# Two-layer attention, convolution and memory trunk for two token groups

A Trainium2 kernel in Tile, and a series of changes to it. Each change is traced through the code, then its result is given.

The kernel runs two layers over token groups "p" (1024 rows) and "s" (512 rows): input projections, windowed, full, differential and memory attention, a short convolution, and an output projection with residual. Matmul operands are split into a rounded `hi` part and a remainder `lo`, and TensorE accumulates the products in PSUM, with VectorE, ScalarE and GpSimd doing the splits, softmaxes and gating. Intermediate results go to DRAM tiles in `S`, while on-chip tiles come from rings keyed by tag (`act`, `bw`, `stk`, `d`, `s` and others), each with a fixed number of slots. Deferred work sits in two Python lists: `TAIL`, the transposes and stores of finished heads, and `BG`, the normalisation steps and some rope tables; `mid()` issues entries of them inside a matmul group. Semaphore waits derived from the traced order of reads and writes order the engines, and `in_order` is given the tiles of each ring.

## The inputs

The reference program's inputs, by name, type and shape:

~~~text
x_prompt: float32 [1, 1024, 1024]
x_sample: float32 [1, 512, 1024]
mem_prompt: float32 [1, 256, 1024]
mem_sample: float32 [1, 256, 1024]
norm_g: float32 [2, 1024]
w_in: float32 [2, 1024, 3840]
w_out: float32 [2, 1280, 1024]
mem_norm_g: float32 [2, 1024]
w_mem_kv: float32 [2, 1024, 512]
mem_qk_g: float32 [2, 2, 64]
conv_w: float32 [1, 3, 512]
swa_qk_g: float32 [1, 2, 64]
swa_sink: float32 [1, 8]
ax_qk_g: float32 [1, 2, 64]
diff_qk_g: float32 [1, 2, 64]
diff_lambda: float32 [1, 4, 64]
diff_subln_g: float32 [1, 128]
~~~

## The kernel

This version passes the check below. Parts that the changes do not touch are left out, as marked.

~~~python
import math
from contextlib import ExitStack
import concourse.bass as bass
import concourse.tile as tile
from concourse import mybir
from concourse._compat import with_exitstack
from concourse.masks import make_identity
F32 = mybir.dt.float32
F32R = mybir.dt.float32r
ACTF = mybir.ActivationFunctionType
ALU = mybir.AluOpType
AXL = mybir.AxisListType
PSUM = bass.MemoryType.PSUM
DRAM = bass.MemoryType.DRAM
D = 1024
KT = D // 128
HD = 64
WINDOW = 128
GRID_W = 64
EPS = 1e-6
NEG = -1e30
TMAX = 1024
GROUPS = {"p": 1024, "s": 512}
# ... lines 24 to 32 left out
CHUNKS = [L0_CHUNKS, L1_CHUNKS]
BUF_TABLE = {
# ... lines 35 to 38 left out
TABS = ["swa_q", "swa_k", "ax_q", "ax_k", "diff_q", "diff_k"]
def in_order(tc, chains):
# ... lines 41 to 47 left out
    for tiles in chains.values():
        prev = None
        for _, ins in sorted((first[t.tensor.name] for t in tiles), key=lambda x: x[0]):
            if prev is not None and prev is not ins:
                tc.add_manual_dep(
# ... lines 53 to 58 left out
def trunk_kernel(ctx: ExitStack, tc: tile.TileContext, a: dict, dbg=None):
    nc = tc.nc
    const = ctx.enter_context(tc.tile_pool(name="const", bufs=1))
    sb = ctx.enter_context(tc.tile_pool(name="sb", bufs=1))
    dr = ctx.enter_context(tc.tile_pool(name="dr", bufs=1, space=DRAM))
    psum = ctx.enter_context(tc.tile_pool(name="psum", bufs=1, space=PSUM))
    BUFS = dict(BUF_TABLE)
    chains = {}
    def ring(pool, shape, dt, tag, nm, stream=""):
        t = pool.tile(shape, dt, tag=tag, name=nm, bufs=BUFS[tag])
        chains.setdefault((tag, stream), []).append(t)
        return t
    def bw(nm):
        return ring(sb, [128, 512], F32, "bw", nm)
    def aw(nm):
        return ring(sb, [128, 512], F32, "aw", nm)
    def et(nm):
        return ring(sb, [128, 1024], F32, "e", nm)
    def small(n, nm):
        return sb.tile([128, n], F32, tag="sm", name=nm, bufs=BUFS["sm"])
    def smalla(n, nm):
        return ring(sb, [128, n], F32, nm, nm)
    def tabt(n, nm):
        return ring(sb, [128, 256], F32, "tb", nm)[:, 0:n]
    def f32(ap):
        return ap.bitcast(F32)
    def dma(out, in_):
        nc.sync.dma_start(
            out=f32(out) if out.dtype == F32R else out, in_=f32(in_) if in_.dtype == F32R else in_
        )
    ident_r = const.tile([128, 128], F32R, name="ident_r")
# ... lines 90 to 93 left out
    mhalf = const.tile([128, 16], F32, name="mhalf")
    nc.vector.memset(mhalf, -0.5)
    ones = const.tile([128, 2], F32, name="ones")
    nc.vector.memset(ones, 1.0)
    wmask = const.tile([128, 2, 128], F32, name="wmask")
    nsink = const.tile([128, 8], F32, name="nsink")
    convw = const.tile([128, 4, 3], F32, name="convw")
    mg = const.tile([128, 2, 2, HD], F32, name="mg")
    gsub = const.tile([128, 1], F32, name="gsub")
    lamb = const.tile([128, 1], F32, name="lamb")
    lam_init = 0.8 - 0.6 * math.exp(-0.3 * 1)
    CW = const.tile([128, 4, 3], F32, name="convw_half")
# ... lines 106 to 124 left out
    def rope_table(nm):
        i = TABS.index(nm)
        g2 = tabt(2 * HD, "g2").rearrange("p (a d) -> p a d", a=2)
        nc.sync.dma_start(out=g2, in_=a["rope_g"][i].partition_broadcast(128))
        cs = ring(sb, [128, 1024], F32, "xh", "cs").rearrange("p (t a d) -> p t a d", t=8, a=2)
        nc.sync.dma_start(out=cs, in_=a["rope"][1 if nm.startswith("ax") else 0])
        nc.gpsimd.tensor_tensor(
            out=cs, in0=cs, in1=g2.unsqueeze(1).to_broadcast([128, 8, 2, HD]), op=ALU.mult
        )
        tab[nm] = dr.tile([128, 8, 2, HD], F32, name=f"tab_{nm}")
        nc.sync.dma_start(out=tab[nm], in_=cs)
    S = {}
    for g, T in GROUPS.items():
        for l in range(2):
            hq = {0: [("q", 0), ("q", 1), ("mq", 0)], 1: [("q", 0), ("q", 1), ("dq", 0), ("dq", 1), ("dk", 0), ("dk", 1), ("mq", 0)]}[l]
            for k in hq:
                S[g, l, *k] = dr.tile([128, 4, T], F32R, name=f"st_{g}{l}{k[0]}{k[1]}")
            S[g, l, "k", 0] = dr.tile([128, 2, T], F32R, name=f"st_{g}{l}k")
            S[g, l, "v", 0] = dr.tile([128, 2, T // 128, 128], F32R, name=f"v_{g}{l}")
            S[g, l, "mk", 0] = dr.tile([128, 4, 256], F32R, name=f"mk_{g}{l}")
            S[g, l, "mv", 0] = dr.tile([128, 4, 2, 128], F32R, name=f"mv_{g}{l}")
            if l:
                for i in range(2):
                    S[g, l, "dv", i] = dr.tile([128, 2, T // 128, 256], F32R, name=f"dv_{g}{l}{i}")
            S[g, l, "zg"] = dr.tile([128, 10, T], F32, name=f"zg_{g}{l}")
            S[g, l, "y"] = dr.tile([128, 10, T], F32, name=f"y_{g}{l}")
        S[g, "x1"] = dr.tile([T, D], F32, name=f"x1_{g}")
        for l in range(2):
            S[g, l, "h"] = dr.tile([128, KT, T], F32, name=f"h_{g}{l}")
    S["m", 1, "h"] = dr.tile([128, KT, 512], F32, name="h_m1")
    def split(out_hi, out_lo, src, lo_eng):
        nc.scalar.copy(out=out_hi, in_=src)
        lo_eng.tensor_tensor(out=out_lo, in0=src, in1=f32(out_hi), op=ALU.subtract)
    def first(f):
        def g(*args, **kw):
            with tc.high_priority():
                return f(*args, **kw)
        return g
    @first
    def load_w(src, n_pairs):
        hi, lo = [], []
        for kp in range(n_pairs):
            lo_ = ring(sb, [128, 2, 256], F32R, "wlo", "wlo")
            h = ring(sb, [128, 2, 256], F32R, "whi", "whi")
            raw = ring(sb, [128, 2, 256], F32, "wraw", "wraw")
            dma(out=raw, in_=src[kp].rearrange("p (k n) -> p k n", k=2))
            split(h, lo_, raw, nc.gpsimd if kp % 2 else nc.vector)
            hi.append(h)
            lo.append(lo_)
        return hi, lo
    def rstd(out, ss, mul, add):
        n = ss.free_size()
        nc.vector.tensor_scalar(out=ss, in0=ss, scalar1=mul, scalar2=add, op0=ALU.mult, op1=ALU.add)
        e = mhalf[:, 0:n]
        if len(ss.shape) == 3:
            e = e.rearrange("p (a b) -> p a b", a=ss.shape[1])
        nc.gpsimd.tensor_tensor(out=out, in0=ss, in1=e, op=ALU.pow)
    BG = []
    def bg(n=1):
        for _ in range(n):
            if BG:
                with tc.high_priority():
                    BG.pop(0)()
    def norm_steps(rows, grow, put, banks="d"):
        hh = {}
        def vec(t):
            x = ring(sb, [128, 1024], F32, "xh", "x")
            dma(out=x, in_=rows[t])
            h = hh[t] = ring(sb, [128, 1024], F32, "xh", "h")
            ss = small(1, "ss")
            nc.scalar.activation(out=h, in_=x, func=ACTF.Square, accum_out=ss)
            rs = small(1, "rs")
            rstd(rs, ss, 1.0 / D, EPS)
            nc.vector.scalar_tensor_tensor(out=h, in0=x, scalar=rs, in1=grow(), op0=ALU.mult, op1=ALU.mult)
        def tr(t, q):
            ps = ring(psum, [128, 4, 128], F32, banks, "hT")
            for k in range(4):
                kk = 4 * q + k
                nc.tensor.transpose(ps[:, k, :], hh[t][:, kk * 128:(kk + 1) * 128], ident)
            put(t, q, ps)
        v = [lambda t=t: vec(t) for t in range(4)]
        x = [lambda t=t, q=q: tr(t, q) for t in range(4) for q in range(2)]
        return [v[0], v[1], x[0], x[1], v[2], x[2], x[3], v[3], x[4], x[5], x[6], x[7]]
    def new_h():
        return [[None, None] for _ in range(4)]
    def put_act(hs):
        def put(t, q, ps):
            for i in range(2):
                if t == 0:
                    hs[2 * q + i][:] = [ring(sb, [128, 2, 512], F32R, "act", f"h{j}") for j in range(2)]
                hi, lo = hs[2 * q + i]
                sl = slice(t * 128, (t + 1) * 128)
                nc.scalar.copy(out=hi[:, :, sl], in_=ps[:, 2 * i:2 * i + 2, :])
                nc.vector.tensor_tensor(
                    out=lo[:, :, sl], in0=ps[:, 2 * i:2 * i + 2, :], in1=f32(hi[:, :, sl]), op=ALU.subtract
                )
        return put
    def put_dram(dst, tok0):
        def put(t, q, ps):
            ht = ring(sb, [128, 512], F32, "stk", "ht").rearrange("p (k t) -> p k t", k=4)
            nc.scalar.copy(out=ht, in_=ps)
            dma(out=dst[:, 4 * q:4 * q + 4, tok0 + t * 128:tok0 + (t + 1) * 128], in_=ht)
        return put
    @first
    def load_act(src, n):
        out = []
        for kp in range(n):
            lo = ring(sb, [128, 2, 512], F32R, "act", "alo")
            hi = ring(sb, [128, 2, 512], F32R, "act", "ahi")
            dma(out=lo, in_=src[:, 2 * kp:2 * kp + 2, :])
            for i in range(2):
                split(hi[:, i, :], lo[:, i, :], f32(lo[:, i, :]), nc.vector)
            out.append((hi, lo))
        return out
    def mm_a(out, hs, sl, w, mid=None):
        whi, wlo = w
        n = 2 * len(hs)
        for k in range(n):
            hi, lo = hs[k // 2]
            h, l_ = hi[:, k % 2, sl], lo[:, k % 2, sl]
            wh, wl = whi[k // 2][:, k % 2, :], wlo[k // 2][:, k % 2, :]
            nc.tensor.matmul(out=out, lhsT=h, rhs=wh, start=(k == 0), stop=False)
            nc.tensor.matmul(out=out, lhsT=h, rhs=wl, start=False, stop=False)
            nc.tensor.matmul(out=out, lhsT=l_, rhs=wh, start=False, stop=(k == n - 1))
            if mid and k == n // 4:
                mid()
    def mm_b(out, hs, w, csl, mid=None):
        whi, wlo = w
        n = 2 * len(hs)
        for k in range(n):
            hi, lo = hs[k // 2]
            h, l_ = hi[:, k % 2, :], lo[:, k % 2, :]
            wh, wl = whi[k // 2][:, k % 2, csl], wlo[k // 2][:, k % 2, csl]
            nc.tensor.matmul(out=out, lhsT=wh, rhs=h, start=(k == 0), stop=False)
            nc.tensor.matmul(out=out, lhsT=wh, rhs=l_, start=False, stop=False)
            nc.tensor.matmul(out=out, lhsT=wl, rhs=h, start=False, stop=(k == n - 1))
            if mid and k == n // 4:
                mid()
    TAIL = []
    def flush(n=0):
        while len(TAIL) > n:
            with tc.high_priority():
                TAIL.pop(0)()
    def between(keep=2):
        if len(TAIL) > keep:
            flush(len(TAIL) - 1)
        else:
            bg()
    def store_stack(t, nh, dst, h0, tok):
        for hp in range(nh // 2):
            st = ring(sb, [128, 2, 2, 128], F32R, "stk", "stk")
            src = t[:, :, 2 * hp:2 * hp + 2, :]
            nc.scalar.copy(out=st[:, :, :, 0:HD], in_=src)
            nc.gpsimd.tensor_tensor(out=st[:, :, :, HD:128], in0=src, in1=f32(st[:, :, :, 0:HD]), op=ALU.subtract)
            def tail(st=st, hp=hp):
                ps = ring(psum, [128, 2, 2, 128], F32R, "d", "stT")
                for h in range(2):
                    for tt in range(2):
                        nc.tensor.transpose(ps[:, h, tt, :], st[:, tt, h, :], ident_r)
                ev = bw("stev").bitcast(F32R).rearrange("p (h t) -> p h t", h=2)
                nc.vector.tensor_copy(out=ev, in_=f32(ps).rearrange("p h t d -> p h (t d)"))
                dma(out=dst[:, h0 + 2 * hp:h0 + 2 * hp + 2, tok:tok + 256], in_=ev)
            TAIL.append(tail)
    @first
    def prep(ps, nh, dst, h0, tok, table=None, gain=None, rq=None):
        raw = bw("raw")[:, 0:2 * nh * HD].rearrange("p (t h d) -> p t h d", t=2, h=nh)
        nc.scalar.copy(out=raw, in_=ps)
# ... lines 292 to 327 left out
    def put_v(ps, nh, d, dst, t0):
        for h in range(nh):
            vt = ring(sb, [128, 512], F32R, "stk", "vt")[:, 0:4 * d].rearrange("p (t e) -> p t e", t=2)
            hi = vt[:, :, 0:d]
            nc.scalar.copy(out=hi, in_=ps[:, :, h, :])
            nc.vector.tensor_tensor(out=vt[:, :, d:2 * d], in0=ps[:, :, h, :], in1=f32(hi), op=ALU.subtract)
            dma(out=dst[:, h, t0:t0 + 2, :], in_=vt)
    @first
    def silu2(ps, nm):
        th = bw(nm)
        nc.scalar.activation(out=th, in_=ps, func=ACTF.Tanh, scale=0.5)
        nc.vector.scalar_tensor_tensor(out=th, in0=th, scalar=1.0, in1=ps, op0=ALU.add, op1=ALU.mult)
        return th
    def load_g(src):
        box = []
        def get():
            if not box:
                grow = ring(sb, [128, D], F32, "grow", "grow")
                dma(out=grow, in_=src.partition_broadcast(128))
                box.append(grow)
            return box[0]
        return get
    RQ = {}
    def rows_of(src, hf=0):
        return [src[(4 * hf + t) * 128:(4 * hf + t + 1) * 128, :] for t in range(4)]
    def load_h(g, l):
        return [load_act(S[g, l, "h"][:, :, hf * 512:(hf + 1) * 512], 4) for hf in range(GROUPS[g] // 512)]
    def in_proj(g, l, hs, ids, ahead=None):
        T = GROUPS[g]
        nt = T // 128
        for ci in ids:
            kind, i = CHUNKS[l][ci]
            if ahead and ci == ids[-1]:
                ahead()
            w = load_w(a["w_in"][l, ci], 4)
            if kind in ("z", "gch", "gbz"):
                if kind == "gch":
                    inner = [bw("inner") for _ in range(T // 512)]
                    INNER[g] = inner
                if kind == "gbz":
                    conv_cols(g, i, INNER[g])
                for hf in range(T // 512):
                    tsl = slice(hf * 512, (hf + 1) * 512)
                    p0 = ring(psum, [128, 512], F32, "d", "pb0")
                    mm_b(p0, hs[hf], w, slice(0, 128), lambda: between(0))
                    if kind == "gch":
                        gc = bw("gc")
                        nc.scalar.copy(out=gc, in_=p0)
                    elif kind == "gbz":
                        cv = CONV[g][hf]
                        nc.vector.tensor_tensor(out=cv, in0=p0, in1=cv, op=ALU.mult)
                    else:
                        z0 = silu2(p0, "z0")
                        dma(out=S[g, l, "zg"][:, i, tsl], in_=z0)
# ... lines 382 to 395 left out
            for tp in range(nt // 2):
# ... lines 397 to 405 left out
                if kind in ("q", "dq", "dk", "mq"):
                    p4 = ps.rearrange("p t (h d) -> p t h d", d=HD)
                    key = (g, l, kind)
                    if kind != "dk" and key not in RQ:
                        nh = 4 if kind == "mq" else 8
                        RQ[key] = const.tile([128, nh, nt], F32, name=f"rq_{g}{l}{kind}")
# ... lines 412 to 426 left out
    INNER, CONV = {}, {}
    def conv_cols(g, c, inner):
        n = len(inner)
        out = []
        for hf in range(n):
            x = inner[hf]
            cv = bw("cv")
            nc.gpsimd.tensor_scalar(
                out=cv, in0=x, scalar1=convw[:, c, 1:2], scalar2=0.5, op0=ALU.mult, op1=ALU.mult
            )
            wl, wr = CW[:, c, 0:1], CW[:, c, 2:3]
            nc.vector.scalar_tensor_tensor(
                out=cv[:, 1:512], in0=x[:, 0:511], scalar=wl, in1=cv[:, 1:512], op0=ALU.mult, op1=ALU.add)
            nc.vector.scalar_tensor_tensor(
                out=cv[:, 0:511], in0=x[:, 1:512], scalar=wr, in1=cv[:, 0:511], op0=ALU.mult, op1=ALU.add)
            if hf > 0:
                nc.vector.scalar_tensor_tensor(
                    out=cv[:, 0:1], in0=inner[hf - 1][:, 511:512], scalar=wl, in1=cv[:, 0:1],
                    op0=ALU.mult, op1=ALU.add)
            if hf < n - 1:
                nc.vector.scalar_tensor_tensor(
                    out=cv[:, 511:512], in0=inner[hf + 1][:, 0:1], scalar=wr, in1=cv[:, 511:512],
                    op0=ALU.mult, op1=ALU.add)
            out.append(cv)
        CONV[g] = out
    def mem_rows():
        return [a[f"mem_{g}"][t * 128:(t + 1) * 128, :] for g in "ps" for t in range(2)]
    def mem_kv(l, hs, ahead=None):
        for ci in range(2):
            if ahead and ci:
                ahead()
            w = load_w(a["w_mem_kv"][l, ci], 4)
            for gi, g in enumerate("ps"):
                ps = ring(psum, [128, 2, 256], F32, "d", "pm")
                for t in range(2):
                    tt = 2 * gi + t
                    mm_a(
                        ps[:, t, :], hs, slice(tt * 128, (tt + 1) * 128), w,
                        between if l else lambda: (flush(2), bg(2)),
                    )
                p4 = ps.rearrange("p t (h d) -> p t h d", d=HD)
                if ci == 0:
                    prep(p4, 4, S[g, l, "mk", 0], 0, 0, gain=mg[:, l, 1, :])
                else:
                    put_v(p4, 4, HD, S[g, l, "mv", 0], 0)
    def load_q(src, shape):
        out = []
        for i, nm in enumerate(("qhh", "qll")):
            t = ring(sb, shape, F32R, nm, nm)
            for r in range(2):
                dma(out=t[64 * r:64 * r + 64], in_=src(slice(64 * i, 64 * i + 64)))
            out.append(t)
        return out
    def scores(out, q2, k):
        nc.tensor.matmul(out=out, lhsT=q2[0], rhs=k, start=True, stop=False)
        nc.tensor.matmul(out=out, lhsT=q2[1], rhs=k, start=False, stop=True)
    def pt_split(ps):
        n = ps.free_size()
        hi = ring(sb, [128, 512], F32R, "pthi", "pthi")[:, 0:n]
        lo = ring(sb, [128, 512], F32R, "ptlo", "ptlo")[:, 0:n]
        nc.scalar.copy(out=hi, in_=ps)
        nc.vector.tensor_tensor(out=lo, in0=ps, in1=f32(hi), op=ALU.subtract)
        return hi, lo
    def fold(o, nm):
        n = o.free_size()
        t = aw(nm)[0:64, 0:n]
        nc.scalar.copy(out=t, in_=o[64:128])
        return t
    def finish_gqa(g, l, o, c0, tok):
        zg = aw("zg")[:, 0:256].rearrange("p (c t) -> p c t", c=2)
        dma(out=zg, in_=S[g, l, "zg"][:, c0:c0 + 2, tok:tok + 128])
        t = fold(o.rearrange("p h t -> p (h t)"), "of").rearrange("p (h t) -> p h t", h=4)
        y = aw("yo")[:, 0:256].rearrange("p (c t) -> p c t", c=2)
        for r in range(2):
            nc.vector.tensor_tensor(
                out=y[64 * r:64 * r + 64], in0=o[0:64, r:4:2, :], in1=t[:, r:4:2, :], op=ALU.add
            )
        nc.gpsimd.tensor_tensor(out=y, in0=y, in1=zg, op=ALU.mult)
        dma(out=S[g, l, "y"][:, c0:c0 + 2, tok:tok + 128], in_=y)
    def load_kv(g, l, j):
        T = GROUPS[g]
        k = ring(sb, [128, 1024], F32R, "k", "k")[:, 0:T]
        dma(out=k, in_=S[g, l, "k", 0][:, j, :])
        v = ring(sb, [128, 8, 256], F32R, "v", "v")[:, 0:T // 128, 0:128]
        dma(out=v, in_=S[g, l, "v", 0][:, j])
        return k, v
    def swa(g, j):
        T = GROUPS[g]
        nt = T // 128
        rq = RQ[g, 0, "q"]
        k, v = load_kv(g, 0, j)
        for qt in range(nt):
            tok = qt * 128
            q2 = load_q(lambda r: S[g, 0, "q", j][r, :, tok:tok + 128], [128, 4, 128])
            b0, b1 = max(qt - 1, 0), min(qt + 2, nt)
            nb = b1 - b0
            W = nb * 128
            es = []
            for hp in range(2):
                nm, sk, su = smalla(2, "nm"), smalla(2, "sk"), smalla(2, "su")
                h0 = 4 * j + 2 * hp
                sc = rq[:, h0:h0 + 2, qt]
                ns = nsink[:, h0:h0 + 2]
                ss = []
                for i in range(2):
                    s = ring(psum, [128, 512], F32, "s", "s")[:, 0:W]
                    scores(s, [x[:, 2 * hp + i, :] for x in q2], k[:, b0 * 128:b1 * 128])
                    for side, cond, c0 in ((0, qt > 0, 0), (1, qt < nt - 1, W - 128)):
                        if cond:
                            nc.vector.tensor_tensor(
                                out=s[:, c0:c0 + 128], in0=s[:, c0:c0 + 128], in1=wmask[:, side, :], op=ALU.add
                            )
                    nc.vector.tensor_reduce(out=nm[:, i:i + 1], in_=s, axis=AXL.X, op=ALU.max, negate=True)
                    ss.append(s)
                nc.vector.tensor_tensor(out=nm, in0=nm, in1=sc, op=ALU.mult)
                nc.vector.tensor_tensor(out=nm, in0=nm, in1=ns, op=ALU.min)
                nc.vector.tensor_tensor(out=sk, in0=nm, in1=ns, op=ALU.subtract)
                nc.scalar.activation(out=sk, in_=sk, func=ACTF.Exp)
                e = et("e").rearrange("p (i k) -> p i k", i=2)[:, :, 0:W]
                for i in range(2):
                    nc.scalar.activation(
                        out=e[:, i, :], in_=ss[i], func=ACTF.Exp, bias=nm[:, i:i + 1],
                        scale=rq[:, h0 + i, qt:qt + 1], accum_out=su[:, i:i + 1],
                    )
                nc.vector.tensor_tensor(out=su, in0=su, in1=sk, op=ALU.add)
                nc.vector.reciprocal(out=su, in_=su)
                for i in range(2):
                    nc.vector.tensor_scalar(
                        out=e[:, i, :], in0=e[:, i, :], scalar1=su[:, i:i + 1], scalar2=0.5,
                        op0=ALU.mult, op1=ALU.mult,
                    )
                es += [e[:, 0, :], e[:, 1, :]]
            o = ring(psum, [128, 512], F32, "o", "o")
            for b in range(nb):
                ps = ring(psum, [128, 512], F32, "t", "pT", "A")
                for h in range(4):
                    nc.tensor.transpose(ps[:, h * 128:(h + 1) * 128], es[h][:, b * 128:(b + 1) * 128], ident)
                for n, x in enumerate(pt_split(ps)):
                    nc.tensor.matmul(
                        out=o, lhsT=v[:, b0 + b, :], rhs=x,
                        start=(b == 0 and n == 0), stop=(b == nb - 1 and n == 1),
                    )
            finish_gqa(g, 0, o.rearrange("p (h t) -> p h t", h=4), 4 + 2 * j, tok)
    def softmax(s, sc, e, su):
        n = s.shape[1]
        nm = smalla(n, "nm")
        nc.vector.tensor_reduce(out=nm, in_=s, axis=AXL.X, op=ALU.max, negate=True)
        nc.vector.tensor_tensor(out=nm, in0=nm, in1=sc, op=ALU.mult)
        exps(s, sc, e, su, nm)
    def exps(s, sc, e, su, nm):
        for j in range(s.shape[1]):
            nc.scalar.activation(
                out=e[:, j, :], in_=s[:, j, :], func=ACTF.Exp, bias=nm[:, j:j + 1], scale=sc[:, j:j + 1],
                accum_out=su[:, j:j + 1],
            )
    def head_softmax(q2, k, T, sc, e):
        n = T // 512
        nm, su = smalla(n, "nm"), smalla(n, "su")
        for i in range(n):
            s = ring(psum, [128, 1, 512], F32, "s", "s")
            scores(s[:, 0, :], q2, k[:, i * 512:(i + 1) * 512])
            m = nm[:, i:i + 1]
            nc.vector.tensor_reduce(out=m, in_=s, axis=AXL.X, op=ALU.max, negate=True)
            nc.vector.tensor_tensor(out=m, in0=m, in1=sc, op=ALU.mult)
            exps(s, sc, e[:, i * 512:(i + 1) * 512].unsqueeze(1), su[:, i:i + 1], m)
        if n == 1:
            nc.vector.reciprocal(out=su, in_=su)
            return su
        mn, f = smalla(1, "sk"), smalla(n, "sx")
        nc.vector.tensor_tensor(out=mn, in0=nm[:, 0:1], in1=nm[:, 1:2], op=ALU.min)
        nc.scalar.activation(out=f, in_=nm, func=ACTF.Exp, bias=mn, scale=-1.0)
        nc.vector.tensor_tensor(out=su, in0=su, in1=f, op=ALU.mult)
        nc.vector.tensor_tensor(out=mn, in0=su[:, 0:1], in1=su[:, 1:2], op=ALU.add)
        nc.vector.reciprocal(out=mn, in_=mn)
        nc.vector.tensor_tensor(out=f, in0=f, in1=mn.to_broadcast([128, n]), op=ALU.mult)
        return f
    def ax(g, j):
        T = GROUPS[g]
        nt = T // 128
        per = 1024 // T
        rq = RQ[g, 1, "q"]
        k, v = load_kv(g, 1, j)
        for qt in range(nt):
            tok = qt * 128
            q2 = load_q(lambda r: S[g, 1, "q", j][r, :, tok:tok + 128], [128, 4, 128])
            o = ring(psum, [128, 4, 128], F32, "o", "o")
            for hp in range(2):
                es = []
                for i in range(2):
                    if i % per == 0:
                        e2 = et("e")
                    e = e2[:, (i % per) * T:(i % per + 1) * T]
                    h = 4 * j + 2 * hp + i
                    f = head_softmax([x[:, 2 * hp + i, :] for x in q2], k, T, rq[:, h:h + 1, qt], e)
                    for n in range(T // 512):
                        c = e[:, n * 512:(n + 1) * 512]
                        nc.gpsimd.tensor_scalar(
                            out=c, in0=c, scalar1=f[:, n:n + 1], scalar2=0.5, op0=ALU.mult, op1=ALU.mult
                        )
                    es.append(e)
                for kc in range(nt // 2):
                    ps = ring(psum, [128, 2, 2, 128], F32, "t", "pT", "A")
                    for b in range(2):
                        kb = (2 * kc + b) * 128
                        for i in range(2):
                            nc.tensor.transpose(ps[:, b, i, :], es[i][:, kb:kb + 128], ident)
                    hi, lo = pt_split(ps.rearrange("p b i t -> p (b i t)"))
                    for b in range(2):
                        for n, x in enumerate((hi, lo)):
                            nc.tensor.matmul(
                                out=o[:, 2 * hp:2 * hp + 2, :].rearrange("p i t -> p (i t)"),
                                lhsT=v[:, 2 * kc + b, :], rhs=x[:, b * 256:(b + 1) * 256],
                                start=(kc == 0 and b == 0 and n == 0),
                                stop=(kc == nt // 2 - 1 and b == 1 and n == 1),
                            )
            finish_gqa(g, 1, o, 2 * j, tok)
    def diff(g, hd, half=None):
        T = GROUPS[g]
# ... lines 645 to 648 left out
        for i in range(2):
            k = ring(sb, [128, 1024], F32R, "k", "k")[:, 0:T]
            dma(out=k, in_=S[g, 1, "dk", hd // 2][:, 2 * (hd % 2) + i, :])
            ks.append(k)
        v = ring(sb, [128, 8, 256], F32R, "v", "v")[:, 0:nt, :]
        dma(out=v, in_=S[g, 1, "dv", hd // 2][:, hd % 2])
        for qp2 in range(nt // 2) if half is None else (2 * half, 2 * half + 1):
            tok = qp2 * 256
            q2 = load_q(
                lambda r: S[g, 1, "dq", hd // 2][r, 2 * (hd % 2):2 * (hd % 2) + 2, tok:tok + 256], [128, 2, 256]
            )
            zg = aw("zg")[:, 0:256]
            dma(out=zg, in_=S[g, 1, "zg"][:, 4 + hd, tok:tok + 256])
            aa = []
            for t in range(2):
                qt = 2 * qp2 + t
                e2, fs = [], []
                for i in range(2):
                    if i % per == 0:
                        eb = et("e")
                    e = eb[:, (i % per) * T:(i % per + 1) * T]
                    fs.append(head_softmax(
                        [x[:, i, t * 128:(t + 1) * 128] for x in q2], ks[i], T,
                        rq[:, 2 * hd + i:2 * hd + i + 1, qt], e,
                    ))
                    e2.append(e)
                for n in range(T // 512):
                    c0, c1 = (x[:, n * 512:(n + 1) * 512] for x in e2)
                    nc.gpsimd.tensor_scalar(
                        out=c1, in0=c1, scalar1=fs[1][:, n:n + 1], scalar2=lamb, op0=ALU.mult, op1=ALU.mult
                    )
                    nc.vector.scalar_tensor_tensor(
                        out=c0, in0=c0, scalar=fs[0][:, n:n + 1], in1=c1, op0=ALU.mult, op1=ALU.subtract
                    )
                aa.append(e2[0])
            o = ring(psum, [128, 512], F32, "o", "o")[:, 0:256]
            for kc in range(nt // 2):
                ps = ring(psum, [128, 2, 2, 128], F32, "t", "pT", "A")
                for b in range(2):
                    kb = (2 * kc + b) * 128
                    for t in range(2):
                        nc.tensor.transpose(ps[:, b, t, :], aa[t][:, kb:kb + 128], ident)
                hi, lo = pt_split(ps.rearrange("p b i t -> p (b i t)"))
                for b in range(2):
                    vh, vl = v[:, 2 * kc + b, 0:128], v[:, 2 * kc + b, 128:256]
                    sl = slice(b * 256, (b + 1) * 256)
                    first, last = kc == 0 and b == 0, kc == nt // 2 - 1 and b == 1
                    nc.tensor.matmul(out=o, lhsT=vh, rhs=hi[:, sl], start=first, stop=False)
                    nc.tensor.matmul(out=o, lhsT=vh, rhs=lo[:, sl], start=False, stop=False)
                    nc.tensor.matmul(out=o, lhsT=vl, rhs=hi[:, sl], start=False, stop=last)
            sq = aw("osq")[:, 0:256]
            nc.scalar.activation(out=sq, in_=o, func=ACTF.Square)
# ... lines 701 to 724 left out
    def mem_attn(g, l, half=None):
        T = GROUPS[g]
        rq = RQ[g, l, "mq"]
        for c in range(2):
            ks, vs = [], []
            k2 = ring(sb, [128, 1024], F32R, "k", "k")[:, 0:512].rearrange("p (h t) -> p h t", h=2)
            dma(out=k2, in_=S[g, l, "mk", 0][:, 2 * c:2 * c + 2, :])
            v2 = ring(sb, [128, 8, 256], F32R, "v", "v")[:, 0:4, 0:128].rearrange("p (h t) d -> p h t d", h=2)
            dma(out=v2, in_=S[g, l, "mv", 0][:, 2 * c:2 * c + 2])
            for qb in range(T // 512) if half is None else (half,):
                tok = qb * 512
                zg = aw("zg")
                dma(out=zg, in_=S[g, l, "zg"][:, 8 + c, tok:tok + 512])
                y = aw("yo")
                for i in range(2):
                    h = 2 * c + i
                    q2 = load_q(lambda r: S[g, l, "mq", 0][r, h, tok:tok + 512], [128, 512])
                    e = et("e").rearrange("p (t k) -> p t k", t=4)
                    su = smalla(4, "su")
                    for t2 in range(0, 4, 2):
                        s = ring(psum, [128, 2, 256], F32, "s", "s")
                        for t in range(2):
                            scores(s[:, t, :], [x[:, (t2 + t) * 128:(t2 + t + 1) * 128] for x in q2], k2[:, i, :])
                        qt = 4 * qb + t2
                        softmax(s, rq[:, h, qt:qt + 2], e[:, t2:t2 + 2, :], su[:, t2:t2 + 2])
                    nc.vector.reciprocal(out=su, in_=su)
                    nc.vector.tensor_scalar(out=su, in0=su, scalar1=0.5, scalar2=None, op0=ALU.mult)
                    nc.vector.tensor_tensor(
                        out=e, in0=e, in1=su.unsqueeze(2).to_broadcast([128, 4, 256]), op=ALU.mult
                    )
                    o = ring(psum, [128, 512], F32, "o", "o")
                    for b in range(2):
                        ps = ring(psum, [128, 512], F32, "t", "pT", "A")
                        for t in range(4):
                            nc.tensor.transpose(ps[:, t * 128:(t + 1) * 128], e[:, t, b * 128:(b + 1) * 128], ident)
                        for n, x in enumerate(pt_split(ps)):
                            nc.tensor.matmul(
                                out=o, lhsT=v2[:, i, b, :], rhs=x, start=(b == 0 and n == 0), stop=(b == 1 and n == 1)
                            )
                    t = fold(o, "of")
                    nc.vector.tensor_tensor(out=y[64 * i:64 * i + 64], in0=o[0:64], in1=t, op=ALU.add)
                nc.gpsimd.tensor_tensor(out=y, in0=y, in1=zg, op=ALU.mult)
                dma(out=S[g, l, "y"][:, 8 + c, tok:tok + 512], in_=y)
    def load_y(g, l, hf):
        return load_act(S[g, l, "y"][:, :, hf * 512:(hf + 1) * 512], 5)
    def out_proj(g, l, hf, ys, ahead=None):
        T = GROUPS[g]
        src = a[f"x_{g}"] if l == 0 else S[g, "x1"]
        dst = S[g, "x1"] if l == 0 else a[f"out_{g}"]
        for ci in range(4):
            if ahead and ci == 3:
                ahead()
            w = load_w(a["w_out"][l, ci], 5)
            for tp in range(2):
                ps = ring(psum, [128, 2, 256], F32, "d", "po")
                for t in range(2):
                    tt = 2 * tp + t
                    mm_a(ps[:, t, :], ys, slice(tt * 128, (tt + 1) * 128), w, lambda: between(0))
                rows = slice(hf * 512 + tp * 256, hf * 512 + (tp + 1) * 256)
                cols = slice(ci * 256, (ci + 1) * 256)
                xr = bw("xr").rearrange("p (t n) -> p t n", t=2)
                dma(out=xr, in_=src[rows, cols].rearrange("(t p) n -> p t n", p=128))
                nc.vector.tensor_tensor(out=xr, in0=ps, in1=xr, op=ALU.add)
                dma(out=dst[rows, cols].rearrange("(t p) n -> p t n", p=128), in_=xr)
    def layer(g, l, hs, ahead=None):
        if l == 0:
            in_proj(g, l, hs, range(0, 3))
            swa(g, 0)
            in_proj(g, l, hs, range(3, 5))
            swa(g, 1)
            in_proj(g, l, hs, range(5, 7))
            mem_attn(g, l)
            in_proj(g, l, hs, range(7, 15), ahead)
        else:
            in_proj(g, l, hs, range(0, 3))
            ax(g, 0)
            in_proj(g, l, hs, range(3, 5))
            ax(g, 1)
            in_proj(g, l, hs, range(5, 9))
            diff(g, 0)
            diff(g, 1)
            in_proj(g, l, hs, range(9, 15), ahead)
            for half in range(GROUPS[g] // 512):
                diff(g, 2, half)
                diff(g, 3, half)
                mem_attn(g, l, half)
    nxt, wait = {}, [lambda: None]
    def ahead(key, load):
        def f():
            bg(len(BG))
            nxt[key] = load()
        return f
    hm, hp = new_h(), [new_h(), new_h()]
    g0, gm0, gm1, g1 = (load_g(a[n][l]) for n, l in (("norm_g", 0), ("mem_norm_g", 0), ("mem_norm_g", 1), ("norm_g", 1)))
    BG.extend(norm_steps(mem_rows(), gm0, put_act(hm), "s"))
    bg(12)
    load_constants()
    rope_table("swa_k")
    rope_table("swa_q")
    BG.extend(norm_steps(rows_of(a["x_p"]), g0, put_act(hp[0]), "s"))
    mem_kv(0, hm)
    bg(12)
    BG.extend(norm_steps(rows_of(a["x_p"], 1), g0, put_act(hp[1]), "s"))
    BG.extend(norm_steps(rows_of(a["x_s"]), g0, put_dram(S["s", 0, "h"], 0)))
    BG.extend(norm_steps(mem_rows(), gm1, put_dram(S["m", 1, "h"], 0)))
    BG.extend([lambda n=n: rope_table(n) for n in TABS[2:]])
    layer("p", 0, hp, ahead("hs", lambda: load_h("s", 0)))
    layer("s", 0, nxt["hs"], ahead("m", lambda: load_act(S["m", 1, "h"], 4)))
    mem_kv(1, nxt["m"], ahead("y0", lambda: load_y("p", 0, 0)))
    out_proj("p", 0, 0, nxt["y0"], ahead("y1", lambda: load_y("p", 0, 1)))
    BG.extend(wait + norm_steps(rows_of(S["p", "x1"]), g1, put_dram(S["p", 1, "h"], 0)))
    out_proj("p", 0, 1, nxt["y1"], ahead("ys", lambda: load_y("s", 0, 0)))
    BG.extend(wait + norm_steps(rows_of(S["p", "x1"], 1), g1, put_dram(S["p", 1, "h"], 512)))
    out_proj("s", 0, 0, nxt["ys"], ahead("hp", lambda: load_h("p", 1)))
    BG.extend(6 * wait + norm_steps(rows_of(S["s", "x1"]), g1, put_dram(S["s", 1, "h"], 0)))
    layer("p", 1, nxt["hp"], ahead("hs", lambda: load_h("s", 1)))
    layer("s", 1, nxt["hs"])
    out_proj("p", 1, 0, load_y("p", 1, 0), ahead("y1", lambda: load_y("p", 1, 1)))
    out_proj("p", 1, 1, nxt["y1"], ahead("ys", lambda: load_y("s", 1, 0)))
    out_proj("s", 1, 0, nxt["ys"])
    in_order(tc, chains)
    if dbg:
        for nm, key in dbg.items():
            dma(out=a[nm], in_=S[key].bitcast(F32))
def host_arrays(inputs):
# ... lines 850 to 853 left out
    def heads(base, n, perm=None):
        perm = np.arange(64) if perm is None else perm
        return np.concatenate([base + 64 * h + perm for h in range(n)])
    def cols(l, kind, i):
# ... lines 858 to 874 left out
    def pieces(w, idx):
        k = w.shape[0]
        return w[:, idx].reshape(k // 256, 2, 128, 256).transpose(0, 2, 1, 3).reshape(k // 256, 128, 512)
# ... lines 878 to 899 left out
    def angles(p, dim):
        inv = np.float32(10000.0) ** (-np.arange(0, dim, 2, dtype=np.float32) / np.float32(dim))
        return p.astype(np.float32)[:, None] * inv.astype(np.float32)[None, :]
# ... lines 903 to 913 left out
_OUTS = [("out_p", (1024, D)), ("out_s", (512, D))]
def build(arrays, dbg=None, dbg_shapes=None):
# ... lines 916 to 918 left out
    for n, v in arrays.items():
        a[n] = nc.dram_tensor(f"in_{n}_dram", v.shape, mybir.dt.from_np(v.dtype), kind="ExternalInput").ap()
    for i, (n, shape) in enumerate(_OUTS):
        a[n] = nc.dram_tensor(f"out_{i}_dram", shape, F32, kind="ExternalOutput").ap()
    for n, shape in (dbg_shapes or {}).items():
        a[n] = nc.dram_tensor(n, shape, F32, kind="ExternalOutput").ap()
# ... lines 925 to 927 left out
def kernel(**inputs):
    from concourse.bass_utils import run_bass_kernel_spmd as _run
    arrays = host_arrays(inputs)
    nc = build(arrays)
    r = _run(nc, [{f"in_{n}_dram": v for n, v in arrays.items()}], core_ids=[0])
    got = [r.results[0][f"out_{i}_dram"] for i in range(len(_OUTS))]
    return tuple(x.reshape((1,) + x.shape) for x in got)
~~~

## The check

Each version is built for the chip and then run in the instruction-level simulator with its race detector on. The run must end, and the outputs must be finite and agree with the reference within bounds. A version can fail by a data race (a PSUM bank conflict among them), a semaphore race, a deadlock, NaN or inf, wrong values, a read of memory that it has not written, or a refusal by the build. The simulator fills memory that was never written with NaN and refuses most reads of bytes that still belong to an earlier tile. Tile gives a tile its slot at its first write; tiles of one tag take their slots in the order in which the code first writes them, while other ready work may be reordered; a deadlock over slots is found when the kernel is built.

## Change 1, to the kernel above

~~~diff
--- before.py
+++ after.py
@@ -258,7 +258,7 @@
             nc.tensor.matmul(out=out, lhsT=wh, rhs=h, start=(k == 0), stop=False)
             nc.tensor.matmul(out=out, lhsT=wh, rhs=l_, start=False, stop=False)
             nc.tensor.matmul(out=out, lhsT=wl, rhs=h, start=False, stop=(k == n - 1))
-            if mid and k == n // 4:
+            if mid and k == n // 2 - 1:
                 mid()
     TAIL = []
     def flush(n=0):
@@ -449,6 +449,8 @@
                     op0=ALU.mult, op1=ALU.add)
             out.append(cv)
         CONV[g] = out
+    CW = const.tile([128, 4, 3], F32, name="convw_half")
+    nc.vector.tensor_scalar(out=CW, in0=convw, scalar1=0.5, scalar2=None, op0=ALU.mult)
     def mem_rows():
         return [a[f"mem_{g}"][t * 128:(t + 1) * 128, :] for g in "ps" for t in range(2)]
     def mem_kv(l, hs, ahead=None):
~~~

The change moves the `mid()` call in `mm_b` from `k == n // 4` to `k == n // 2 - 1`, and adds, after `conv_cols`, a second `CW` tile filled from `convw`. Two things are to be checked: whether the steps run by `mid()` at the later point find their ring slots without a deadlock, and whether `convw` is written before the added `tensor_scalar` reads it.

`mm_b` gets `hs[hf]` of four pairs, so `n` is 8 and the call moves from after `k` = 2 to after `k` = 3. The three matmuls now ahead of `mid()` write only `out`, which had its slot at `k == 0`, and read activation and weight tiles traced before the group. No tag's order of first writes changes, and these matmuls wait for nothing that `mid()` makes. No circle over slots arises.

`convw = const.tile([128, 4, 3], F32, name="convw")` only declares a tile. `mhalf` and `ones` get a `nc.vector.memset` on the next line; `convw` does not. The call that by its name fills the constants, `load_constants()`, stands after the first `bg(12)`; its body is among the lines left out.

The added `tensor_scalar` with `in0=convw` stands in the body of `trunk_kernel` between two `def` lines, so it is issued as the body passes it, ahead of that call. No earlier write exists for it to wait on, and a later fill is ordered behind it. It reads 12 floats per partition that nothing has written, and the simulator refuses that read.

Verdict: it reads memory that it has not written, or goes out of bounds.

Result: the version read memory that it had not written, or went out of bounds.

~~~text
RuntimeError: Attempt to read data for sbuf tensor convw_79 (id: 12) accessed memory that's uninitialized
~~~

## Change 2, to the kernel above

~~~diff
--- before.py
+++ after.py
@@ -246,7 +246,7 @@
             nc.tensor.matmul(out=out, lhsT=h, rhs=wh, start=(k == 0), stop=False)
             nc.tensor.matmul(out=out, lhsT=h, rhs=wl, start=False, stop=False)
             nc.tensor.matmul(out=out, lhsT=l_, rhs=wh, start=False, stop=(k == n - 1))
-            if mid and k == n // 4:
+            if mid and k == n // 2 - 1:
                 mid()
     def mm_b(out, hs, w, csl, mid=None):
         whi, wlo = w
~~~

The change moves the `mid()` call in `mm_a` from `k == n // 4` to `k == n // 2 - 1`. Two things are to be checked: whether the work `mid()` issues inside the open accumulation group leaves that group's PSUM bank untouched, and whether the tiles that `between`, `flush` and `bg` take at the later point get their slots without a circular wait.

`out` in `mem_kv` and `out_proj` is `ps[:, t, :]`, half of a [128, 2, 256] F32 tile, which is 2 KiB per partition and so one PSUM bank. What `mid()` writes in PSUM is `hT` or `stT`, each also 2 KiB and in another slot while `ps` is live. The Trainium skill's page "PSUM — Partial Sum Buffer" states that a starting matmul clears written-bits only in the bank it writes, so the open group's bits stay set. The group for `t` = 1 starts after `t` = 0 has stopped.

`n` is 8 for four pairs and 10 for five, so the call comes after `k` = 3 or `k` = 4 instead of 2, still once per group. The three or six matmuls that now precede it write only `out`, whose slot was given at `k == 0`, and read `hs` and `w` tiles traced before the group. Each tag keeps its order of first writes. The moved matmuls wait for no tile of `between`, `flush` or `bg`, so every tile those take is freed by the same readers and no circular wait is added.

Verdict: it passes the check.

Result: the version passed the check.

## Change 3, on top of change 2

~~~diff
--- before.py
+++ after.py
@@ -567,39 +567,34 @@
                         start=(b == 0 and n == 0), stop=(b == nb - 1 and n == 1),
                     )
             finish_gqa(g, 0, o.rearrange("p (h t) -> p h t", h=4), 4 + 2 * j, tok)
-    def softmax(s, sc, e, su):
-        n = s.shape[1]
-        nm = smalla(n, "nm")
-        nc.vector.tensor_reduce(out=nm, in_=s, axis=AXL.X, op=ALU.max, negate=True)
-        nc.vector.tensor_tensor(out=nm, in0=nm, in1=sc, op=ALU.mult)
-        exps(s, sc, e, su, nm)
-    def exps(s, sc, e, su, nm):
-        for j in range(s.shape[1]):
-            nc.scalar.activation(
-                out=e[:, j, :], in_=s[:, j, :], func=ACTF.Exp, bias=nm[:, j:j + 1], scale=sc[:, j:j + 1],
-                accum_out=su[:, j:j + 1],
+    def softmax(parts, sc, e, su):
+        n, np_ = parts[0].shape[1], len(parts)
+        nm = smalla(n * np_, "nm")
+        for i, s in enumerate(parts):
+            nc.vector.tensor_reduce(out=nm[:, n * i:n * i + n], in_=s, axis=AXL.X, op=ALU.max, negate=True)
+        for i in range(1, np_):
+            nc.vector.tensor_tensor(out=nm[:, 0:1], in0=nm[:, 0:1], in1=nm[:, i:i + 1], op=ALU.min)
+        nc.vector.tensor_tensor(out=nm[:, 0:n], in0=nm[:, 0:n], in1=sc, op=ALU.mult)
+        sx = su if np_ == 1 else smalla(np_, "sx")
+        for i, s in enumerate(parts):
+            for j in range(n):
+                nc.scalar.activation(
+                    out=e[i][:, j, :], in_=s[:, j, :], func=ACTF.Exp, bias=nm[:, j:j + 1], scale=sc[:, j:j + 1],
+                    accum_out=sx[:, i + j:i + j + 1],
+                )
+        for i in range(1, np_):
+            nc.vector.tensor_tensor(
+                out=su, in0=sx[:, 0:1] if i == 1 else su, in1=sx[:, i:i + 1], op=ALU.add
             )
-    def head_softmax(q2, k, T, sc, e):
-        n = T // 512
-        nm, su = smalla(n, "nm"), smalla(n, "su")
-        for i in range(n):
+        nc.vector.reciprocal(out=su, in_=su)
+    def head_softmax(q2, k, T, sc, su, e):
+        parts, es = [], []
+        for n0 in range(0, T, 512):
             s = ring(psum, [128, 1, 512], F32, "s", "s")
-            scores(s[:, 0, :], q2, k[:, i * 512:(i + 1) * 512])
-            m = nm[:, i:i + 1]
-            nc.vector.tensor_reduce(out=m, in_=s, axis=AXL.X, op=ALU.max, negate=True)
-            nc.vector.tensor_tensor(out=m, in0=m, in1=sc, op=ALU.mult)
-            exps(s, sc, e[:, i * 512:(i + 1) * 512].unsqueeze(1), su[:, i:i + 1], m)
-        if n == 1:
-            nc.vector.reciprocal(out=su, in_=su)
-            return su
-        mn, f = smalla(1, "sk"), smalla(n, "sx")
-        nc.vector.tensor_tensor(out=mn, in0=nm[:, 0:1], in1=nm[:, 1:2], op=ALU.min)
-        nc.scalar.activation(out=f, in_=nm, func=ACTF.Exp, bias=mn, scale=-1.0)
-        nc.vector.tensor_tensor(out=su, in0=su, in1=f, op=ALU.mult)
-        nc.vector.tensor_tensor(out=mn, in0=su[:, 0:1], in1=su[:, 1:2], op=ALU.add)
-        nc.vector.reciprocal(out=mn, in_=mn)
-        nc.vector.tensor_tensor(out=f, in0=f, in1=mn.to_broadcast([128, n]), op=ALU.mult)
-        return f
+            scores(s[:, 0, :], q2, k[:, n0:n0 + 512])
+            parts.append(s)
+            es.append(e[:, n0:n0 + 512].unsqueeze(1))
+        softmax(parts, sc, es, su)
     def ax(g, j):
         T = GROUPS[g]
         nt = T // 128
@@ -617,12 +612,11 @@
                         e2 = et("e")
                     e = e2[:, (i % per) * T:(i % per + 1) * T]
                     h = 4 * j + 2 * hp + i
-                    f = head_softmax([x[:, 2 * hp + i, :] for x in q2], k, T, rq[:, h:h + 1, qt], e)
-                    for n in range(T // 512):
-                        c = e[:, n * 512:(n + 1) * 512]
-                        nc.gpsimd.tensor_scalar(
-                            out=c, in0=c, scalar1=f[:, n:n + 1], scalar2=0.5, op0=ALU.mult, op1=ALU.mult
-                        )
+                    su = smalla(1, "su")
+                    head_softmax([x[:, 2 * hp + i, :] for x in q2], k, T, rq[:, h:h + 1, qt], su, e)
+                    nc.gpsimd.tensor_scalar(
+                        out=e, in0=e, scalar1=su, scalar2=0.5, op0=ALU.mult, op1=ALU.mult
+                    )
                     es.append(e)
                 for kc in range(nt // 2):
                     ps = ring(psum, [128, 2, 2, 128], F32, "t", "pT", "A")
@@ -662,24 +656,22 @@
             aa = []
             for t in range(2):
                 qt = 2 * qp2 + t
-                e2, fs = [], []
+                e2, su = [], smalla(2, "su")
                 for i in range(2):
                     if i % per == 0:
                         eb = et("e")
                     e = eb[:, (i % per) * T:(i % per + 1) * T]
-                    fs.append(head_softmax(
+                    head_softmax(
                         [x[:, i, t * 128:(t + 1) * 128] for x in q2], ks[i], T,
-                        rq[:, 2 * hd + i:2 * hd + i + 1, qt], e,
-                    ))
+                        rq[:, 2 * hd + i:2 * hd + i + 1, qt], su[:, i:i + 1], e,
+                    )
                     e2.append(e)
-                for n in range(T // 512):
-                    c0, c1 = (x[:, n * 512:(n + 1) * 512] for x in e2)
-                    nc.gpsimd.tensor_scalar(
-                        out=c1, in0=c1, scalar1=fs[1][:, n:n + 1], scalar2=lamb, op0=ALU.mult, op1=ALU.mult
-                    )
-                    nc.vector.scalar_tensor_tensor(
-                        out=c0, in0=c0, scalar=fs[0][:, n:n + 1], in1=c1, op0=ALU.mult, op1=ALU.subtract
-                    )
+                nc.gpsimd.tensor_scalar(
+                    out=e2[1], in0=e2[1], scalar1=su[:, 1:2], scalar2=lamb, op0=ALU.mult, op1=ALU.mult
+                )
+                nc.vector.scalar_tensor_tensor(
+                    out=e2[0], in0=e2[0], scalar=su[:, 0:1], in1=e2[1], op0=ALU.mult, op1=ALU.subtract
+                )
                 aa.append(e2[0])
             o = ring(psum, [128, 512], F32, "o", "o")[:, 0:256]
             for kc in range(nt // 2):
@@ -746,8 +738,7 @@
                         for t in range(2):
                             scores(s[:, t, :], [x[:, (t2 + t) * 128:(t2 + t + 1) * 128] for x in q2], k2[:, i, :])
                         qt = 4 * qb + t2
-                        softmax(s, rq[:, h, qt:qt + 2], e[:, t2:t2 + 2, :], su[:, t2:t2 + 2])
-                    nc.vector.reciprocal(out=su, in_=su)
+                        softmax([s], rq[:, h, qt:qt + 2], [e[:, t2:t2 + 2, :]], su[:, t2:t2 + 2])
                     nc.vector.tensor_scalar(out=su, in0=su, scalar1=0.5, scalar2=None, op0=ALU.mult)
                     nc.vector.tensor_tensor(
                         out=e, in0=e, in1=su.unsqueeze(2).to_broadcast([128, 4, 256]), op=ALU.mult
~~~

The change replaces the per-part softmax and its rescaling with a `softmax` that takes one maximum over all score parts before any `Exp`. Two things are to be checked: whether the `s` ring can keep all parts of a head live until their `Exp` reads, and whether `nm`, `sx` and `su` hold the right column for each part and head at every read.

`swa` keeps two `s` tiles in `ss` and runs both `tensor_reduce` calls before either `Exp`, so the `s` ring has at least two slots. The new `head_softmax` makes `T` / 512 parts: two for "p", one for "s". `softmax` reduces both, then one `Exp` per part reads and frees it. For its slot the next head's first part waits at most for such `Exp` reads, of this head or an earlier one. The `et("e")` calls stand in the same lines and order as in the version it starts from, so the `Exp` outputs ask for no extra slot.

For two parts `n` is 1: the reductions fill `nm` columns 0 and 1, `ALU.min` leaves the negated overall maximum in column 0, and both `Exp` calls use it with `sc`. Their sums go to `sx` columns 0 and 1, and are added into `su` before `reciprocal`. With one part `sx` is `su`. In `mem_attn` `n` is 2, and index `j` picks matching columns of `nm`, `sc` and `su`. `diff` passes `su[:, i:i + 1]` and later reads `su[:, 1:2]` and `su[:, 0:1]`, the columns of those heads.

Verdict: it passes the check.

Result: the version passed the check.
